# A change to a kernel

A Trainium2 kernel in Tile. Each change is traced through the code before it is run; then its result is given, and at the end why.

## The inputs

From the reference program:

~~~python
D_MODEL = 1024
BATCH = 1
SEQ = 1024
DEPTH = 2
HEAD_DIM = 64
NSA_HEADS = 8
NSA_GROUPS = 2
NSA_HPG = NSA_HEADS // NSA_GROUPS
CMP_BLOCK = 32
CMP_STRIDE = 16
CMP_HIDDEN = 256
SEL_BLOCK = 64
N_SEL = 8
WINDOW = 512
FORCE_BONUS = 1e4
DSA_HEADS = 8
IDX_HEADS = 4
IDX_DIM = 64
DSA_TOPK_MAX = 256
Q_BLOCK = 128
N_BUCKETS = 32
T5_MAX_DIST = 128
N_ATTN_HEADS = NSA_HEADS + DSA_HEADS
LRU_WIDTH = 512
LRU_BLOCKS = 8
LRU_BLOCK_DIM = LRU_WIDTH // LRU_BLOCKS
CONV_WIDTH = 4
LRU_C = 8.0
MLSTM_HEADS = 4
MLSTM_DIM = 128
MLSTM_WIDTH = MLSTM_HEADS * MLSTM_DIM
MLSTM_CHUNK = 64
PLE_DIM = 256
RMS_EPS = 1e-6
NEG = -1e30
N_EVEN = (DEPTH + 1) // 2
N_ODD = DEPTH // 2
NSA_WIDTH = NSA_HEADS * HEAD_DIM
DSA_WIDTH = DSA_HEADS * HEAD_DIM
NSA_KV = NSA_GROUPS * HEAD_DIM
ATTN_SPLITS = (NSA_WIDTH, 6 * NSA_KV, 3 * NSA_HEADS, NSA_WIDTH,
               DSA_WIDTH, HEAD_DIM, HEAD_DIM, IDX_HEADS * IDX_DIM, IDX_DIM, IDX_HEADS, DSA_WIDTH)
ATTN_IN = sum(ATTN_SPLITS)
~~~

The reference program's inputs, by name, type and shape:

~~~text
x: float32 [1, 1024, 1024]
p: float32 [2, 1, 1024, 256]
norm_g: float32 [2, 1024]
final_g: float32 [1024]
ple_w: float32 [2, 256, 1024]
ple_gate_w: float32 [2, 1024, 1024]
t5_table: float32 [32, 16]
attn_w_in: float32 [1, 1024, 3292]
attn_w_out: float32 [1, 1024, 1024]
cmp_pos_k: float32 [1, 32, 64]
cmp_w1_k: float32 [1, 2048, 256]
cmp_w2_k: float32 [1, 256, 64]
cmp_pos_v: float32 [1, 32, 64]
cmp_w1_v: float32 [1, 2048, 256]
cmp_w2_v: float32 [1, 256, 64]
rec_w_in: float32 [1, 1024, 3592]
rec_w_out: float32 [1, 1024, 1024]
lru_conv_w: float32 [1, 4, 512]
lru_conv_b: float32 [1, 512]
lru_wa: float32 [1, 8, 64, 64]
lru_ba: float32 [1, 512]
lru_wx: float32 [1, 8, 64, 64]
lru_bx: float32 [1, 512]
lru_lambda: float32 [1, 512]
mlstm_conv_w: float32 [1, 4, 1024]
mlstm_conv_b: float32 [1, 1024]
mlstm_b_i: float32 [1, 4]
mlstm_b_f: float32 [1, 4]
~~~

## The kernel

This version passes the check below. Parts that the changes do not touch are left out, as marked.

~~~python
import math
from contextlib import ExitStack
import numpy as np
import concourse.bass as bass
import concourse.tile as tile
from concourse import mybir
from concourse._compat import with_exitstack
F32 = mybir.dt.float32
F32R = mybir.dt.float32r
BF = mybir.dt.bfloat16
I32 = mybir.dt.int32
AF = mybir.ActivationFunctionType
OP = mybir.AluOpType
AX = mybir.AxisListType
S = 1024
D = 1024
KT = 8
NT = 8
BIG = 1e30
INF = 3e38
AHEAD, MID = 5, 1
EVAC = 2000
LATE_Z = ()
TINY = 1.1754943508222875e-38
EPS = 1e-6
C_ID, C_W, C_CM, C_FORCE, C_ANY, C_TRI, C_LAST, C_MLC, C_END = 0, 128, 512, 640, 768, 769, 897, 1025, 1153
def rd(ap):
    return ap.bitcast(F32)
@with_exitstack
def trunk_kernel(ctx: ExitStack, tc: tile.TileContext, a, out):
    nc = tc.nc
    T, V, A, G = nc.tensor, nc.vector, nc.scalar, nc.gpsimd
    const = ctx.enter_context(tc.tile_pool(name="const", bufs=1))
    wq = nc.gpsimd
    h1 = ctx.enter_context(tc.tile_pool(name="h1", bufs=8))
    dram = ctx.enter_context(tc.tile_pool(name="dram", bufs=1, space=bass.MemoryType.DRAM))
    def wide(pool, shape, dt=F32, name="wide"):
        return pool.tile(list(shape), dt, name=name, tag="wide")
    def tmp(dt=F32, name="tmp", shape=(128, 512)):
        return tmpp.tile(list(shape), dt, name=name, tag="tmp")
    def mm2(name="mm2"):
        return psum.tile([128, 1024], F32, name=name, tag="mm", bufs=2)
    def mm1(name="mm1"):
        return psum.tile([128, 512], F32, name=name, tag="m1", bufs=3)
    def mmn(name):
        return psum.tile([128, 512], F32, name=name, tag="n1", bufs=1)
    scopes = {}
    def enter(name, **kw):
        scopes[name] = ExitStack()
        return scopes[name].enter_context(tc.tile_pool(name=name, reuse_waits="tile", **kw))
    def leave(*names):
        for n in names:
            scopes.pop(n).close()
    l0 = enter("l0", bufs=1)
    psum = enter("ps0", bufs=1, space=bass.MemoryType.PSUM)
    xp = enter("xp", bufs=1)
    rel = enter("rel", bufs=4)
    wts, stage = enter("wts", bufs=2), 2
    bigp = enter("big", bufs=7)
    small = enter("small", bufs=1)
    tmpp = enter("tmp0", bufs=5)
    def big(dt=F32, name="big", shape=(128, 1024)):
        return bigp.tile(list(shape), dt, name=name, tag="big")
    def key(dt=F32R, name="key"):
        return l0.tile([128, 1024], dt, name=name, tag="key", bufs=5)
    cst = const.tile([128, 128], F32, name="cst")
    cst0 = l0.tile([128, C_TRI - C_W], F32, name="cst0")
    ident = cst[:, C_ID:C_ID + 128]
    gn = const.tile([128, 3, KT], F32, name="gn")
    ones = const.tile([128, 1], F32, name="ones")
    V.memset(ones, 1.0)
    zero = const.tile([128, 1], F32, name="zero")
    V.memset(zero, 0.0)
    junkc = const.tile([128, 1], F32, name="junkc")
    zb = const.tile([128, 1], BF, name="zb")
    V.memset(zb, 0.0)
    lo, hi = slice(0, 64), slice(64, 128)
    def split(h, l, src, eng=V):
        A.activation(h, src, AF.Copy)
        eng.tensor_tensor(l, src, rd(h), op=OP.subtract)
    HALF = (slice(0, 512), slice(512, 1024))
    def square_sum(x, acc):
        sq = tmp(name="sq")
        A.activation(sq, x, AF.Square)
        if acc is None:
            return sq
        V.tensor_tensor(sq, acc, sq, OP.add)
        return sq
    def rstd(acc):
        ps = mmn("ps_ss")
# ... lines 91 to 93 left out
        v = small.tile([128, 3, n], F32, name="rs", bufs=2)
# ... lines 95 to 106 left out
    def halves(pool, name):
        w = [wide(pool, (128, 2, 2, 512), F32R, name) for _ in range(KT // 2)]
        return [(w[k // 2][:, k % 2, 0], w[k // 2][:, k % 2, 1]) for k in range(KT)]
    def scaled(x, g, k, h, l):
        A.activation(h, x, AF.Copy, scale=gn[:, g, k:k + 1])
        V.scalar_tensor_tensor(l, x, gn[:, g, k:k + 1], rd(h), op0=OP.mult, op1=OP.subtract)
    def norms(acc, cols, rows, i):
        c, r = rstd(acc)
        V.tensor_copy(cols[:, i * 4:i * 4 + 4], c)
        A.activation(rows[:, HALF[i]], r, AF.Copy)
    def weights(src, shape, dst=None, space=None):
        a, b = shape
        wh, wl = dst or (wts.tile([128, 1024], F32R, name="wh", tag="wh"),
                         wts.tile([128, 1024], F32R, name="wl", tag="wl"))
        step = max(1, 512 // b)
        for i in range(0, a, step):
            m = min(step, a - i) * b
            w = space or wts.tile([128, 512], F32, name="w", tag="w", bufs=stage)
            wq.dma_start(w[:, :m].rearrange("p (a b) -> p a b", b=b), src[:, i:min(a, i + step)])
            split(wh[:, i * b:i * b + m], wl[:, i * b:i * b + m], w[:, :m], G)
        return [(wh[:, i * b:i * b + b], wl[:, i * b:i * b + b]) for i in range(a)]
    def mm3(ps, wh, wl, xh, xl, first, last):
        T.matmul(ps, wh, xh, start=first, stop=False)
        T.matmul(ps, wh, xl, start=False, stop=False)
        T.matmul(ps, wl, xh, start=False, stop=last)
    def proj(src, X, nk=KT, w=None):
        w = w or weights(src, (nk, 128))
        ps = mm2("ps_proj")
        for c, sl in enumerate(HALF):
            for k in range(nk):
                mm3(ps[:, sl], *w[k], *X[c][k], k == 0, k == nk - 1)
        return ps
    def tokens(X, t, k):
        sl = slice(t % 4 * 128, t % 4 * 128 + 128)
        h, l = X[t // 4][k]
        return h[:, sl], l[:, sl]
    def pair(dt=F32R, n=("kh", "kl")):
        return big(dt, n[0]), big(dt, n[1])
    def times_norm(ps, scale=1.0):
        for sl in HALF:
            t = tmp(name="pn")
            V.scalar_tensor_tensor(t, ps[:, sl], scale, nrow[:, sl], op0=OP.mult, op1=OP.mult)
            yield sl, t
    def stack_q(ps, dst):
        for sl, t in times_norm(ps):
            for e in range(2):
                own, oth = slice(e * 64, e * 64 + 64), slice(64 - e * 64, 128 - e * 64)
                A.activation(dst[e][own, sl], t[own], AF.Copy)
                V.tensor_tensor(dst[e][oth, sl], t[own], rd(dst[e][own, sl]), OP.subtract)
    def stack_k(t, own, kh, kl):
        oth = slice(64 - own.start, 128 - own.start)
        A.activation(kh[own], t[own], AF.Copy)
        A.activation(kh[oth], t[own], AF.Copy)
        V.tensor_tensor(kl[own], t[own], rd(kh[own]), OP.subtract)
        V.tensor_tensor(kl[oth], t[own], rd(kh[own]), OP.subtract)
    def stack_hl(t, own, k):
        oth = slice(64 - own.start, 128 - own.start)
        A.activation(k[own], t[own], AF.Copy)
        V.tensor_tensor(k[oth], t[own], rd(k[own]), OP.subtract)
# ... lines 166 to 168 left out
    wbx = xp.tile([128, 4224], F32R, name="wbx", tag="x")
    wb = []
    ncol = const.tile([128, NT], F32, name="ncol")
    nrow = const.tile([128, S], F32, name="nrow")
    A.activation(ncol[:, :1], zero, AF.Sqrt)
    X = [halves(h1, "x0") for _ in range(2)]
    xin, win = [], []
    def load_x(i, k):
        x = key(F32, "x") if len(xin) < 5 else big(name="x")
        xin.append(x.rearrange("p (a b) -> p a b", a=2))
        nc.sync.dma_start(xin[-1], a["x"][k:k + 2, :, HALF[i]].rearrange("k p s -> p k s"))
    def load_wb(w, n):
        w = w[:, :n * 348].rearrange("p (a b) -> p a b", a=n)
        nc.sync.dma_start(w, a["wb"][:, len(win):len(win) + n, :])
        win.extend(w[:, j] for j in range(n))
    load_x(0, 0)
    for j in range(2):
        load_wb(wts.tile([128, 512], F32, name="w", tag="w", bufs=stage), 1)
    load_x(0, 2)
    load_wb(small.tile([128, 1024], F32, name="wb", tag="bt"), 2)
    load_x(0, 4)
    load_wb(big(name="wb"), 2)
    load_x(0, 6)
    load_wb(big(name="wb"), 2)
# ... lines 193 to 205 left out
    tok = l0.tile([128, NT, 348], F32, name="tok")
# ... lines 207 to 209 left out
        ps = banks[t] if t < 7 else mm2("ps_tok")
# ... lines 211 to 215 left out
    V.tensor_scalar(wi, wi, 0.0625, None, op0=OP.mult)
# ... lines 217 to 221 left out
    ps = proj(a["wa"][2], X)
    ki, kb = pair(), key()
    for sl, t in times_norm(ps):
        stack_k(t, lo, ki[0][:, sl], ki[1][:, sl])
        stack_hl(t, hi, kb[:, sl])
    xall = xp.tile([128, 4224], F32, name="xall", tag="x")
    mall = l0.tile([128, 4224], BF, name="mall")
    xs, ms = {}, {}
    POOL = ()
    for t in range(2, NT):
        n = 128 * (t + 1)
        xs[t] = xall[:, 64 * t * (t + 1) - 384:64 * t * (t + 1) - 384 + n]
        ms[t] = mall[:, 64 * t * (t + 1) - 384:64 * t * (t + 1) - 384 + n]
        for h in range(4):
            for c in range(0, n, 512):
# ... lines 237 to 242 left out
                r = rel.tile([128, 512], F32, name="relu", tag="relu")
# ... lines 244 to 246 left out
                else:
                    e.scalar_tensor_tensor(x, r[:, :m], wi[:, t, h:h + 1], x, op0=OP.mult, op1=OP.add)
        V.tensor_tensor(xs[t][:, n - 128:], xs[t][:, n - 128:], cst0[:, C_CM - C_W:C_CM - C_W + 128], OP.add)
    sm = small.tile([128, 288], F32, name="sm")
    nc.gpsimd.dma_start(sm, a["sm"])
    pos, w2 = sm[:, :32].rearrange("p (a b) -> p a b", a=2), sm[:, 32:288].rearrange("p (a b c) -> p a b c", a=2, b=2)
    t5 = tmp(name="t5", shape=(96, 32))
    nc.sync.dma_start(t5, a["t5"])
    tb = small.tile([96, 16], F32, name="tb")
    tbb = small.tile([97, 16], BF, name="tbb")
    tbp = small.tile([96, 16], BF, name="tbp")
    ohb = small.tile([97, 383], BF, name="ohb")
    nc.gpsimd.dma_start(ohb, a["oh"])
    V.memset(tbb[96:97], BIG)
    V.tensor_tensor(tb, t5[:, 16:], t5[:, :16], OP.subtract)
    for c in range(3):
        V.tensor_copy(tbp, tb)
        V.tensor_copy(tbb[c * 32:c * 32 + 32], tbp[c * 32:c * 32 + 32])
        V.tensor_tensor(tb, tb, tbp, OP.subtract)
    bd = dram.tile([4, 128, 4, 256], F32, name="bd")
    for b in range(0, 8, 2):
        biasn = small.tile([128, 16, 64], F32, name="biasn", tag="bt")
        for d in range(2):
            ps = mm1("ps_b")
            for i in range(32):
                j = (b + d) * 32 + i
                T.matmul(ps[:, i * 16:(i + 1) * 16], ohb[:, 255 - j:383 - j], tbb, start=True, stop=True)
            A.activation(biasn[:, :, d * 32:(d + 1) * 32], ps.rearrange("p (j h) -> p h j", h=16), AF.Copy)
        for g in range(4):
            nc.sync.dma_start(bd[g, :, :, b * 32:b * 32 + 64], biasn[:, g * 4:g * 4 + 4])
    biasc = l0.tile([128, 8, 120], F32, name="biasc")
    G.memset(biasc[:, :, :48], 0.0)
    G.memset(biasc[:, :, 63:], BIG)
    ps = mm1("ps_bc")
    for i in range(15):
        c = i - 8
        T.matmul(ps[:, i * 16:(i + 1) * 16], ohb[:, 96 - 16 * c:224 - 16 * c], tbb, start=True, stop=True)
    A.activation(biasc[:, :, 48:63], ps[:, :240].rearrange("p (j h) -> p h j", h=16)[:, :8], AF.Copy)
    qd = dram.tile([4, NT, 64, 2, 4, 128], F32, name="qd")
    zd = dram.tile([8, 128, S], F32, name="zd")
    ks, kw = [key(), key()], [key(), key()]
    def keys_of_groups(t, dst, sl):
        stack_hl(t, lo, dst[0][:, sl])
        stack_hl(t, hi, dst[1][:, sl])
    act_t = (2, 5, 7)
    thr = const.tile([128, 6], F32, name="thr")
    for t in range(2, NT):
        V.memset(thr[:, t - 2:t - 1], 511.5 - 128 * (t + 1) if t in act_t else 255.5)
    cnt = const.tile([128, 6], F32, name="cnt")
    pre = const.tile([128, 6], I32, name="pre")
    cand = const.tile([128, 6], I32, name="cand")
    ncand = const.tile([128, 6], F32, name="ncand")
    keep = const.tile([128, 6], I32, name="keep")
    junk = xp.tile([128, 1024], mybir.dt.uint8, name="junk")
    junka = xp.tile([128, 1024], mybir.dt.int8, name="junka")
    def count(t, thresh, op, dst):
        n = 128 * (t + 1)
        V.tensor_scalar(junk[:, :n], xs[t], thresh, None, op0=op, op1=OP.add, accum_out=dst)
    for t in range(2, NT):
        count(t, 0.0, OP.is_ge, cnt[:, t - 2:t - 1])
    V.tensor_scalar(pre, cnt, 255.5, -1.0, op0=OP.is_lt, op1=OP.mult)
    for bit in range(30, -1, -1):
        V.tensor_scalar(cand, pre, 1 << bit, None, op0=OP.bitwise_xor)
        V.tensor_scalar(ncand, cand.bitcast(F32), -1.0, None, op0=OP.mult)
        for t in range(2, NT):
            j = slice(t - 2, t - 1)
            if t in act_t:
                A.activation(junka[:, :128 * (t + 1)], xs[t], AF.Sign, bias=ncand[:, j], accum_out=cnt[:, j])
            else:
                count(t, cand[:, j].bitcast(F32), OP.is_ge, cnt[:, j])
        V.tensor_tensor(keep, cnt, thr, OP.is_ge)
        V.copy_predicated(pre, keep, cand)
    kth = const.tile([128, 6], F32, name="kth")
    V.tensor_scalar(ncand, pre.bitcast(F32), -1.0, None, op0=OP.mult)
    V.tensor_tensor(kth, pre.bitcast(F32), ncand, OP.max)
    V.tensor_scalar(kth, kth, TINY, None, op0=OP.is_ge)
    V.tensor_tensor(kth, kth, pre.bitcast(F32), OP.mult)
    for t in range(2, NT):
        j = slice(t - 2, t - 1)
        n = 128 * (t + 1)
        w = small.tile([128, 1024], F32, name="tk", tag="bt")
        V.tensor_scalar(w[:, :n], xs[t], kth[:, j], INF, op0=OP.is_lt, op1=OP.mult)
        V.tensor_tensor_reduce(w[:, :n], w[:, :n], xs[t], 1.0, INF, OP.add, OP.min, kth[:, j])
        count(t, kth[:, j], OP.is_gt, cnt[:, j])
        V.tensor_scalar(cnt[:, j], cnt[:, j], -1.0, 256.0, op0=OP.mult, op1=OP.add)
        V.tensor_scalar(junk[:, :n], xs[t], kth[:, j], None, op0=OP.is_equal)
        rank = w
        V.tensor_tensor_scan(rank[:, :n], junk[:, :n], zero.to_broadcast([128, n]), 0.0, op0=OP.add, op1=OP.max)
        V.scalar_tensor_tensor(rank[:, :n], rank[:, :n], cnt[:, j], junk[:, :n], op0=OP.is_le, op1=OP.mult)
        V.scalar_tensor_tensor(xs[t], xs[t], kth[:, j], rank[:, :n], op0=OP.is_gt, op1=OP.add)
        V.tensor_scalar(ms[t], xs[t], -1.0, -BIG, op0=OP.add, op1=OP.mult)
    def store_q(c, q2, t0, n):
        for i in range(2):
            for e in range(2):
                nc.sync.dma_start(qd[c // 2, t0:t0 + n, :, i, (c % 2) * 2 + e, :].rearrange("t d q -> d t q"),
                                  rd(q2[i][e * 64:e * 64 + 64, :n * 128]).rearrange("d (t q) -> d t q", t=n))
    for c in range(8):
        ps = proj(a["wa"][7 + c], X)
        with tc.high_priority(offset=EVAC):
            for i, (sl, t) in enumerate(times_norm(ps, -0.125)):
                q2 = [tmp(F32R, "qst") for _ in range(2)]
                split(*q2, t, G)
                store_q(c, q2, i * 4, 4)
    def half_proj(ps, c, i, out):
        w = weights(a["wa"][c], (KT, 128))
        for k in range(KT):
            mm3(ps, *w[k], *X[i][k], k == 0, k == KT - 1)
        V.tensor_tensor(out, ps, nrow[:, HALF[i]], OP.mult)
    def z_store(c, sl, t, g):
        A.activation(g, t, AF.Tanh, scale=0.5)
        V.scalar_tensor_tensor(t, g, 1.0, t, op0=OP.add, op1=OP.mult)
        nc.sync.dma_start(zd[c, :, sl], t)
    def z_gate(c):
        if c in LATE_Z:
            ps, t = mm1("ps_z"), tmp(name="zp")
            half_proj(ps, 15 + c, 0, t)
            z_store(c, HALF[0], t, tmp(name="zg"))
        else:
            ps = proj(a["wa"][15 + c], X)
            with tc.high_priority(offset=EVAC):
                for sl, t in times_norm(ps):
                    z_store(c, sl, t, tmp(name="zg"))
# ... lines 369 to 371 left out
    def blocks_of(w, ps):
        src = []
        for g in range(2):
            own = slice(g * 64, g * 64 + 64)
            k2 = big(name="kc2")
            V.tensor_tensor(k2[lo], ps[own], nrow[own], OP.mult)
            A.activation(k2[hi, :1023], k2[lo, 1:], AF.Copy)
            src.append(k2)
        for q in range(2):
            bt = big(name="blk")
            b = bt.rearrange("p (l g c) -> p l g c", l=8, g=2)
            V.memset(b[:, :, :, 63:], 0.0)
            for g in range(2):
                k2 = src[g][:]
                win = bass.AP(tensor=k2.tensor, offset=k2.offset + q * 16, ap=[k2.ap[0], [2, 8], [16, 63]])
                V.tensor_tensor(b[:, :, g, :63], win,
                                pos[:, w, q * 8:q * 8 + 8].unsqueeze(2).to_broadcast([128, 8, 63]), OP.add)
            blk[w].append(bt)
    kcs = l0.tile([128, 128], F32R, name="kcs")
    vc2 = l0.tile([128, 2, 64], F32, name="vc2")
    def compress(w):
        ps = mm1("ps_hid")
        for q in range(4):
            w1 = big(name="w1", shape=(128, 4, 256))
            nc.sync.dma_start(w1, a["w1"][w][:, q * 4:q * 4 + 4, :])
            for i in range(4):
                j = q * 4 + i
                T.matmul(ps[:, :256], blk[w][j // 8][:, (j % 8) * 128:(j % 8) * 128 + 128], w1[:, i],
                         start=j == 0, stop=j == 15)
        hid = tmp(name="hid", shape=(128, 256))
        A.activation(hid, ps[:, :256], AF.Tanh, scale=0.5)
        V.scalar_tensor_tensor(hid, hid, 1.0, ps[:, :256], op0=OP.add, op1=OP.mult)
        pt = mm1("ps_hidt")
        for c in range(2):
            T.transpose(pt[:, c * 128:(c + 1) * 128], hid[:, c * 128:(c + 1) * 128], ident)
        hidt = tmp(name="hidt", shape=(128, 2, 128))
        A.activation(hidt.rearrange("p a b -> p (a b)"), pt[:, :256], AF.Copy, scale=0.5)
        ps = mm1("ps_cmp")
        if w == 0:
            for c in range(2):
                T.matmul(ps[:64, :128], w2[:, 0, c, :], hidt[:, c, :], start=c == 0, stop=c == 1)
            stack_hl(ps[:, :128], lo, kcs)
        else:
            for c in range(2):
                T.matmul(ps[:, :64], hidt[:, c, :], w2[:, 1, c, :], start=c == 0, stop=c == 1)
            for g in range(2):
                A.activation(vc2[lo, g], ps[g * 64:g * 64 + 64, :64], AF.Copy)
                A.activation(vc2[hi, g], ps[g * 64:g * 64 + 64, :64], AF.Copy)
    def first_keys(c, dst):
        ps, t = mm1("ps_kw"), tmp(name="kwp")
        half_proj(ps, c, 0, t)
        keys_of_groups(t, dst, HALF[0])
    blocks_of(0, proj(a["wa"][3], X))
    ps = proj(a["wa"][4], X)
# ... lines 426 to 430 left out
    leave("tmp0", "small", "big", "wts", "rel", "xp", "ps0")
    small = enter("att", bufs=2)
    wts, stage = enter("wfirst", bufs=1, side="right"), 1
    def pieces(src, space=None):
        w = []
        for i in (0, 4):
            v = wts.tile([128, 2, 512], F32R, name="wf", tag="wf", bufs=2)
            w += weights(src[:, i:i + 4], (4, 128), (v[:, 0], v[:, 1]), space if i else None)
        return w
    psum = enter("ps1", bufs=1, space=bass.MemoryType.PSUM)
    wm = cst0[:, :384]
    def scores(t, g, h, q, keys, k0, far, near, scale, vi):
        n = 128 * (t + 1) - k0
        nf = max(0, 128 * (t - 1) - k0)
        L = small.tile([128, 1024], F32, name="L", bufs=6)
        st = small.tile([128, 4], F32, name="st", bufs=8)
        prev = INF
        k = 0
        cut = [0, n] if n <= 512 else [0, min(512, nf), n]
        for c, m in zip(cut, np.diff(cut).tolist()):
            s = psum.tile([128, 512], F32, name="ps_s", tag="s", bufs=3)
            for i in range(2):
                T.matmul(s[:, :m], q[:, i, h, :], keys[:, k0 + c:k0 + c + m], start=i == 0, stop=i == 1)
            for x, y in ((c, min(nf, c + m)), (max(nf, c), c + m)):
                if x >= y:
                    continue
                if x < nf:
                    pen, view = far(x, y)
                else:
                    pen, view = near[:, x - nf:y - nf], lambda v: v
                V.tensor_tensor_reduce(view(L[:, x:y]), view(s[:, x - c:y - c]), pen, 1.0, prev, OP.add, OP.min,
                                       st[:, k:k + 1])
                prev = st[:, k:k + 1]
                k = 1 - k
        A.activation(L[:, :n], L[:, :n], AF.Exp, bias=prev, scale=-1.0, accum_out=st[:, 2:3])
        V.reciprocal(st[:, 3:4], st[:, 2:3])
        if scale is None:
            V.tensor_scalar(L[:, :n], L[:, :n], st[:, 3:4], None, op0=OP.mult)
        else:
            (G if vi < 2 else V).tensor_scalar(L[:, :n], L[:, :n], st[:, 3:4], scale, op0=OP.mult, op1=OP.mult)
        return L
    def transposed(L, t, k0):
        nk = t + 1 - k0 // 128
        ps = []
        for b in range(0, nk, 4):
            m = min(4, nk - b)
            pt = psum.tile([128, 512], F32, name="ps_pt", tag="pt", bufs=3)
            for i in range(m):
                T.transpose(pt[:, i * 128:(i + 1) * 128], L[:, (b + i) * 128:(b + i + 1) * 128], ident)
            p = small.tile([128, 512], F32, name="pt", bufs=4)
            A.activation(p[:, :m * 128], pt[:, :m * 128], AF.Copy)
            ps += [p[:, i * 128:(i + 1) * 128] for i in range(m)]
        return ps
    def weighted(ps, O, d, last):
        h, k0, vi = d["h"], d["k0"], d["vi"]
        rows = slice((h % 2) * 64, (h % 2) * 64 + 64)
        c = h // 2 + (2 if vi == 4 else 0)
        cols = slice(c * 128, c * 128 + 128)
        for i, p in enumerate(ps):
            T.matmul(O[rows, cols], tok[:, k0 // 128 + i, vi * 64:vi * 64 + 64], p, start=False, stop=last and i == len(ps) - 1,
                     skip_group_check=True)
    def compressed(g, t, q):
        s = psum.tile([128, 512], F32, name="ps_c", tag="c", bufs=1)
# ... lines 494 to 497 left out
        pc = small.tile([128, 4, 64], F32, name="pc")
        st = small.tile([128, 4, 4], F32, name="stc")
# ... lines 500 to 504 left out
        A.activation(pc, pc, AF.Exp, scale=-1.0)
# ... lines 506 to 516 left out
        else:
            V.tensor_tensor(pc, pc, bc(st[:, 2]), OP.mult)
            V.scalar_tensor_tensor(pc, pc, TINY, pc, op0=OP.is_ge, op1=OP.mult)
            w = small.tile([128, 160], F32, name="imp")
# ... lines 521 to 530 left out
        pt = psum.tile([128, 512], F32, name="ps_ct", tag="c", bufs=1)
        for i in range(2):
            T.transpose(pt[:, i * 128:(i + 1) * 128], pc[:, 2 * i:2 * i + 2].rearrange("p h c -> p (h c)"), ident)
        p = small.tile([128, 256], F32, name="pct", bufs=1)
# ... lines 535 to 538 left out
    bias = {}
    def load(p, t):
        u = Block()
        u.t, u.p, u.q = t, p, {}
        for g in (p, 2 + p):
            u.q[g] = small.tile([128, 2, 4, 128], F32R, name="q", bufs=4)
            for e in range(2):
                nc.sync.dma_start(rd(u.q[g][e * 64:e * 64 + 64]), qd[g, t])
            if g not in bias:
                bias[g] = small.tile([128, 4, 256], F32, name="bias", bufs=4)
                nc.sync.dma_start(bias[g], bd[g])
        u.z = small.tile([128, 4, 128], F32, name="z")
        for i, c in enumerate((2 * p, 4 + 2 * p)):
            nc.sync.dma_start(u.z[:, 2 * i:2 * i + 2], zd[c:c + 2, :, t * 128:(t + 1) * 128].rearrange("c d s -> d c s"))
        return u
    def prepare(u):
        t, g = u.t, u.p
        n = 128 * (t + 1)
        nf = max(0, 128 * (t - 1))
        nn = n - nf
        blocks = lambda x: x.rearrange("p (b c) -> p b c", c=64)
        same = lambda v: v
        u.cmp, sel = compressed(g, t, u.q[g])
        k0 = max(0, t - 4) * 128
        w0 = 0 if t >= 4 else 128
        win, chosen, dsa = [], [], []
        for h in range(4):
            mul = lambda b: gate[:, t, (g * 4 + h) * 3 + b:(g * 4 + h) * 3 + b + 1]
            near = bias[g][:, h, 256 - nn:]
            win.append(dict(g=g, h=h, keys=kw[g], k0=k0, near=near, scale=mul(2), vi=2 + g,
                            far=lambda x, y: (wm[:, w0 + x:w0 + y], same)))
            def sel_mask(near=near):
                nm = small.tile([128, 256], F32, name="nm", bufs=3)
                G.tensor_tensor(blocks(nm[:]), blocks(near),
                                sel[:, nf // 64:n // 64].unsqueeze(2).to_broadcast([128, 4, 64]), op=OP.add)
                return nm
            if sel is None:
                more = dict(near=near, far=lambda x, y: (zero.to_broadcast([128, y - x]), same))
            else:
                more = dict(near=sel_mask, far=lambda x, y: (
                    sel[:, x // 64:y // 64].unsqueeze(2).to_broadcast([128, (y - x) // 64, 64]), blocks))
            chosen.append(dict(g=g, h=h, keys=ks[g], k0=0, scale=mul(1), vi=g, **more))
            near = bias[2 + g][:, h, 256 - nn:]
            def top_mask(near=near):
                nm = small.tile([128, 256], F32, name="nm", bufs=3)
                G.tensor_tensor(nm, near, ms[t][:, nf:n], op=OP.add)
                return nm
            dsa.append(dict(g=2 + g, h=h, keys=kb, k0=0, near=top_mask if t >= 2 else near, scale=None, vi=4,
                            far=lambda x, y: (ms[t][:, x:y], same)))
        u.heads = [x for wd in zip(win, dsa) for x in wd] + chosen
        for d in u.heads:
            d["t"], d["q"] = t, u.q[d["g"]]
    def begin(u):
        u.O = psum.tile([128, 512], F32, name="ps_o", tag="o", bufs=1)
        T.matmul(u.O, zb.to_broadcast([128, 128]), zb.to_broadcast([128, 512]), start=True, stop=False, skip_group_check=True)
        for e in (lo, hi):
            T.matmul(u.O[e, :256], vc2[e, u.p, :], u.cmp[e, :], start=False, stop=False, skip_group_check=True)
    Y = [{}, {}]
    def finish(u):
        c, p = u.t // 4, u.p
        sl = slice(u.t % 4 * 128, u.t % 4 * 128 + 128)
        y = small.tile([128, 4, 128], F32, name="y")
        V.scalar_tensor_tensor(y, u.O.rearrange("p (a b) -> p a b", a=4), 0.5, u.z, op0=OP.mult, op1=OP.mult)
        for i, k in enumerate((2 * p, 4 + 2 * p)):
            if k not in Y[c]:
                Y[c][k] = wide(h1, (128, 2, 2, 512), F32R, "y")
            h, l = Y[c][k][:, :, 0, sl], Y[c][k][:, :, 1, sl]
            A.activation(h, y[:, 2 * i:2 * i + 2], AF.Copy)
            G.tensor_tensor(l, y[:, 2 * i:2 * i + 2], rd(h), op=OP.subtract)
    def attention():
        fw = pieces(a["wa"][6], small.tile([128, 512], F32, name="fill", bufs=1))
        order = [(p, t) for t in range(NT) for p in range(2)]
        with tc.high_priority(offset=1000):
            blocks = [load(*order[i]) for i in range(2)]
        prepare(blocks[0])
        units = [(u, k) for u in range(len(order)) for k in range(12)]
        pend = {}
        def projections():
            w = fw
            todo = [(kw, 6, 1), (ks, 5, 1)] + [(None, 15 + c, 1) for c in LATE_Z]
            for n, (kind, c, i) in enumerate(todo):
                ps = psum.tile([128, 512], F32, name="ps_fill", tag="pt", bufs=3)
                t = small.tile([128, 512], F32, name="fill", bufs=1)
                for k in range(KT):
                    mm3(ps, *w[k], *X[i][k], k == 0, k == KT - 1)
                    if k < KT - 1:
                        yield
                V.tensor_tensor(t, ps, nrow[:, HALF[i]], OP.mult)
                if kind is None:
                    z_store(c - 15, HALF[i], t, ps)
                else:
                    keys_of_groups(t, kind, HALF[i])
                w = pieces(a["wa"][todo[n + 1][1]] if n + 1 < len(todo) else a["wo"][0, 0])
                yield
            nonlocal_w.append(w)
        nonlocal_w = []
        fill = projections()
        def mask(j):
            if j < len(units):
                i, k = units[j]
                d = blocks[i].heads[k]
                if callable(d["near"]):
                    d["near"] = d["near"]()
        mask(0)
        mask(1)
        for j in range(len(units) + AHEAD):
            if j >= 2:
                next(fill, None)
            if j < len(units):
                i, k = units[j]
                mask(j + 2)
                pend[j] = scores(**blocks[i].heads[k])
                if k == 1 and i + 1 < len(order):
                    if i:
                        blocks.append(load(*order[i + 1]))
                    prepare(blocks[i + 1])
            b = j - AHEAD + MID
            if 0 <= b < len(units):
                i, k = units[b]
                d = blocks[i].heads[k]
                pend[b] = transposed(pend[b], d["t"], d["k0"])
            c = j - AHEAD
            if 0 <= c:
                i, k = units[c]
                u = blocks[i]
                d = u.heads[k]
                if k == 0:
# ... lines 666 to 670 left out
    first = attention()
    wq = nc.sync
    leave("ps1", "att", "l0")
    h2 = ctx.enter_context(tc.tile_pool(name="h2", bufs=8, reuse_waits="tile"))
    Y = [[(Y[c][k // 2 * 2][:, k % 2, 0], Y[c][k // 2 * 2][:, k % 2, 1]) for k in range(KT)] for c in range(2)]
    def sub_layer_end(l, Y, xin, consume, first=None):
        x1 = [halves(h2, "x1") for c in range(2)]
        for c in range(KT):
            ps = proj(a["wo"][l, c], Y, w=first if c == 0 else None)
            for i, sl in enumerate(HALF):
                xr = tmp(name="xr")
                nc.sync.dma_start(xr, xin[c][:, sl])
                V.tensor_tensor(xr, ps[:, sl], xr, OP.add)
                split(*x1[i][c], xr)
        pe = ple.tile([128, 2, 2, 2, 512], F32R, name="pe")
        P = [[(pe[:, c, k, 0], pe[:, c, k, 1]) for k in range(2)] for c in range(2)]
# ... lines 687 to 694 left out
        def gated(c, i, ps, pp):
            sl = HALF[i]
            x = xo[c][:, sl]
            A.activation(x, ps, AF.Sigmoid)
            V.tensor_tensor(x, pp, x, OP.mult)
            V.tensor_tensor(x, x, rd(x1[i][c][0]), OP.add)
            V.tensor_tensor(x, x, rd(x1[i][c][1]), OP.add)
            accs[i] = square_sum(x, accs[i])
        def embed(pp, w, i):
            for k in range(2):
                mm3(pp, *w[k], *P[i][k], k == 0, k == 1)
        def gate_sum(ps, w, i):
            for k in range(KT):
                mm3(ps, *w[k], *x1[i][k], k == 0, k == KT - 1)
        def embed_weights(c):
            v = ple.tile([128, 2, 256], F32R, name="wple", bufs=2)
            return weights(a["plew"][l, c], (2, 128), (v[:, 0], v[:, 1]))
        held = {}
        def hold(c):
            dst = None
            if c < 6:
                v = wide(h1, (128, 2, 1024), F32R, "wg")
                dst = v[:, 0], v[:, 1]
            v = ple.tile([128, 2, 256], F32R, name="wheld", bufs=4)
            held[c] = weights(a["plew"][l, c], (2, 128), (v[:, 0], v[:, 1])), weights(a["gatew"][l, c], (KT, 128), dst)
# ... lines 720 to 738 left out
    xd = dram.tile([KT, 128, S], F32, name="xd")
    X = []
    def next_layer(i, x, acc):
        X.append(halves(h2, "x1n"))
        for c in range(KT):
            nc.sync.dma_start(xd[c, :, HALF[i]], x[c][:, HALF[i]])
            scaled(x[c][:, HALF[i]], 1, c, *X[i][c])
        norms(acc, ncol, nrow, i)
    wts, stage = enter("wts", bufs=2), 2
# ... lines 748 to 750 left out
    small = enter("small", bufs=2)
# ... lines 752 to 755 left out
    small = enter("small", bufs=2)
    vx = l1.tile([128, NT, 4, 129], F32, name="vx")
    G.memset(vx[:, :, :, 128:], 1.0)
    lif = l1.tile([128, NT, 8], F32, name="lif")
    rb = [[], []]
    for grp, k, m in ((0, 0, 3), (0, 3, 3), (0, 6, 2), (1, 0, 4), (1, 4, 4)):
        dst = None
# ... lines 763 to 777 left out
    cst1 = l1.tile([128, C_END - C_TRI], F32, name="cst1")
    nc.sync.dma_start(cst1, a["cst"][:, C_TRI:])
    vec = l1.tile([128, 3, 4], F32, name="vec")
    nc.sync.dma_start(vec, a["vecs"])
    cw = l1.tile([128, 12, 5], F32, name="cw")
    nc.sync.dma_start(cw[:, :4], a["convc"])
    nc.sync.dma_start(cw[:, 4:], a["convd"])
    bif = l1.tile([128, 8], F32, name="bif")
    nc.sync.dma_start(bif, bass.AP(tensor=a["bif"].tensor, offset=a["bif"].offset, ap=[[0, 128], [1, 8]]))
# ... lines 787 to 801 left out
    QK = 0.25 * 128 ** -0.5
    N32 = NT * 4
    lf = l1.tile([128, NT, 4], F32, name="lf")
    li = l1.tile([128, NT, 4], F32, name="li")
# ... lines 806 to 816 left out
    for sl in HALF:
        row.append(tmp(name="row"))
# ... lines 819 to 821 left out
    bm = l1.tile([128, 2, N32], F32, name="bm")
    ps = mm1("ps_bm")
    T.matmul(ps[:, :N32], cst1[:, C_TRI - C_TRI:C_TRI - C_TRI + 128], flat(lf), start=True, stop=True)
    V.tensor_copy(bm[:, 0], ps[:, :N32])
    ps = mm1("ps_m")
# ... lines 827 to 829 left out
    ps = mm1("ps_last")
    T.matmul(ps[:, :2 * N32], cst1[:, C_LAST - C_TRI:C_LAST - C_TRI + 128], flat(bm), start=True, stop=True)
    lastv = l1.tile([128, 2, N32], F32, name="lastv")
    V.tensor_copy(flat(lastv), ps[:, :2 * N32])
    b_, m_, bl_, ml_ = bm[:, 0], bm[:, 1], lastv[:, 0], lastv[:, 1]
    gt = l1.tile([128, 6, N32], F32, name="gt")
    PREV, U, AS, WK, KEEP, EMN = range(6)
    mp = l1.tile([128, N32], F32, name="mp")
# ... lines 838 to 849 left out
    def rec(dt=F32, name="rec"):
        return l1.tile([128, 512], dt, name=name, tag="rec", bufs=4)
    def conv(ps, c, half, x):
        w = tmp(name="cin", shape=(128, 515))
        if half:
            V.tensor_tensor(w, ps[:, 509:], nrow[:, 509:], OP.mult)
        else:
            V.memset(w[:, :3], 0.0)
            V.tensor_tensor(w[:, 3:], ps[:, :512], nrow[:, :512], OP.mult)
        A.activation(x, w[:, 3:], AF.Identity, bias=cw[:, c, 4:5], scale=cw[:, c, 3:4])
        for i in range(3):
            V.scalar_tensor_tensor(x, w[:, i:i + 512], cw[:, c, i:i + 1], x, op0=OP.mult, op1=OP.add)
        return x
    s8 = softplus_of_minus(vec[:, 2], l1.tile([128, 5, 4], F32, name="spl"))
    V.tensor_scalar(s8, s8, -8.0, None, op0=OP.mult)
    V.tensor_scalar(vec[:, 1], vec[:, 1], 0.5, None, op0=OP.mult)
    v = l1.tile([128, 2, 1024], F32R, name="gws")
# ... lines 867 to 871 left out
        ps = proj(a["ra"][c], X)
        for half, sl in enumerate(HALF):
# ... lines 874 to 900 left out
    C = l1.tile([128, 4, 129], F32, name="C")
    ht = [wide(h1, (128, 2, S), F32, "ht") for _ in range(2)]
    ht = [ht[c // 2][:, c % 2] for c in range(4)]
    for t in range(NT):
        sl = slice(t * 128, (t + 1) * 128)
# ... lines 906 to 910 left out
        e = small.tile([128, 512], F32, name="e", tag="e")
# ... lines 912 to 917 left out
        V.scalar_tensor_tensor(e, pS, QK, e, op0=OP.mult, op1=OP.mult)
        num = small.tile([128, 4, 129], F32, name="num")
# ... lines 920 to 936 left out
        d = small.tile([128, 2, 4], F32, name="den")
# ... lines 938 to 947 left out
        if t < NT - 1:
# ... lines 949 to 951 left out
            kw_ = small.tile([128, 512], F32, name="kw", tag="e")
# ... lines 953 to 962 left out
    Y = [[], []]
# ... lines 964 to 982 left out
    def finish_all(i, x, acc):
        _, r = rstd(acc)
        for c in range(KT):
            o = x[c][:, HALF[i]]
            V.scalar_tensor_tensor(o, o, gn[:, 2, c:c + 1], r, op0=OP.mult, op1=OP.mult)
            nc.sync.dma_start(out[c][:, HALF[i]], o)
    tmpp = enter("tmp3", bufs=6)
    ple = enter("ple", bufs=1)
    small = enter("small", bufs=2)
    sub_layer_end(1, Y, xd, finish_all)
    leave("small", "ple", "tmp3", "ps2", "wts")
_NAMES = ["x", "p", "gn", "cst", "oh", "sm", "t5", "wa", "wb", "w1", "wo", "plew", "gatew",
          "ra", "rb", "convc", "convd", "gates", "vecs"]
def _constants():
# ... lines 997 to 1015 left out
    bucket = np.where(n < 16, n, np.minimum(large, 31))
    oh = np.zeros((97, 383), np.float32)
    for i, d in enumerate(dist):
        oh[[96] if d < 0 else [bucket[i], 32 + bucket[i], 64 + bucket[i]], i] = 1.0
    return c, oh
def _layout(i):
    o = {}
    tiles = lambda w: w.reshape(-1, 128, w.shape[-1])
    chunks = lambda w: np.ascontiguousarray(
        w.reshape(w.shape[0] // 128, 128, w.shape[1] // 128, 128).transpose(2, 1, 0, 3))
    vec = lambda v: v.reshape(-1, 128).T
    o["x"] = tiles(i["x"][0].T)
    o["p"] = np.stack([i["p"][l, 0].T.reshape(2, 128, S) for l in range(2)])
    o["gn"] = np.stack([vec(i["norm_g"][0]), vec(i["norm_g"][1]), vec(i["final_g"])], 1)
    o["cst"], o["oh"] = _constants()
    w = i["attn_w_in"][0]
    cols = lambda s, n: w[:, s:s + n]
    o["wa"] = chunks(np.concatenate([cols(2456, 256), cols(2712, 64), cols(2328, 64), cols(512, 256), cols(768, 128),
                                     cols(1024, 128), cols(0, 512), cols(1816, 512), cols(1304, 512),
                                     cols(2780, 512)], 1))
    wb = np.concatenate([cols(896, 128), cols(1152, 128), cols(2392, 64), cols(1280, 24), cols(2776, 4)], 1)
    o["wb"] = tiles(wb).transpose(1, 0, 2)
    o["w1"] = np.stack([i["cmp_w1_k"][0], i["cmp_w1_v"][0]]).reshape(2, 16, 128, 256).transpose(0, 2, 1, 3)
    sm = np.zeros((128, 288), np.float32)
    sm[:, :32] = np.stack([i["cmp_pos_k"][0], i["cmp_pos_v"][0]]).reshape(2, 16, 128).transpose(2, 0, 1).reshape(128, 32)
    sm[:, 32:] = np.stack([i["cmp_w2_k"][0], i["cmp_w2_v"][0]]).reshape(2, 2, 128, 64).transpose(2, 0, 1, 3).reshape(128, 256)
    o["sm"] = sm
    o["t5"] = np.concatenate([np.tile(i["t5_table"], (3, 1)), np.tile(i["t5_table"][31], (96, 1))], 1)
    o["wo"] = np.stack([chunks(i["attn_w_out"][0]), chunks(i["rec_w_out"][0])])
    o["plew"] = np.stack([chunks(i["ple_w"][l]) for l in range(2)])
    o["gatew"] = np.stack([chunks(i["ple_gate_w"][l]) for l in range(2)])
    w = i["rec_w_in"][0]
    o["ra"] = chunks(np.concatenate([cols(0, 512), cols(1024, 1024), cols(512, 512), cols(2568, 1024)], 1))
    o["rb"] = tiles(cols(2048, 520)).transpose(1, 0, 2)
    o["convc"] = np.concatenate([i["lru_conv_w"][0], i["lru_conv_b"]], 0).reshape(5, 4, 128).transpose(2, 1, 0)
    o["convd"] = np.concatenate([i["mlstm_conv_w"][0], i["mlstm_conv_b"]], 0).reshape(5, 8, 128).transpose(2, 1, 0)
    gw = np.stack([i["lru_wa"][0], i["lru_wx"][0]])
    bd = np.zeros((2, 4, 2, 64, 2, 64), np.float32)
    for q in range(2):
        bd[:, :, q, :, q, :] = gw.reshape(2, 4, 2, 64, 64)[:, :, q]
    o["gates"] = bd.reshape(2, 4, 128, 128).transpose(2, 0, 1, 3)
    o["vecs"] = np.stack([vec(i["lru_ba"][0]), vec(i["lru_bx"][0]), vec(i["lru_lambda"][0])], 1)
    o["bif"] = np.concatenate([i["mlstm_b_i"][0], i["mlstm_b_f"][0]])[None]
    return {k: np.ascontiguousarray(v, np.float32) for k, v in o.items()}
def kernel(**inputs):
# ... lines 1061 to 1064 left out
    for name, arr in _layout({k: np.asarray(v) for k, v in inputs.items()}).items():
        arrays[f"in_{name}_dram"] = arr
        aps[name] = nc.dram_tensor(f"in_{name}_dram", arr.shape, mybir.dt.from_np(arr.dtype), kind="ExternalInput").ap()
    out = nc.dram_tensor("out_0_dram", (KT, 128, S), F32, kind="ExternalOutput").ap()
# ... lines 1069 to 1074 left out
~~~

## The check

Each version is built for the chip and then run in the instruction-level simulator with its race detector on. The run must end, and the outputs must be finite and agree with the reference within bounds. A version can fail by a data race, a semaphore race, a deadlock, NaN or inf, wrong values, a read of memory that it has not written, or a refusal by the build. The simulator fills memory that was never written with NaN and refuses most reads of bytes that still belong to an earlier tile. Tile gives a tile its slot at its first write; tiles of one tag take their slots in the order in which the code first writes them, while other ready work may be reordered; a deadlock over slots is found when the kernel is built.

## Change 1, to the kernel above

~~~diff
--- before.py
+++ after.py
@@ -20,6 +20,8 @@
 INF = 3e38
 AHEAD, MID = 5, 1
 EVAC = 2000
+LOAD, PREP = 1, 5
+GAP = 6
 LATE_Z = ()
 TINY = 1.1754943508222875e-38
 EPS = 1e-6
@@ -55,8 +57,8 @@
     psum = enter("ps0", bufs=1, space=bass.MemoryType.PSUM)
     xp = enter("xp", bufs=1)
     rel = enter("rel", bufs=4)
+    bigp = enter("big", bufs=7)
     wts, stage = enter("wts", bufs=2), 2
-    bigp = enter("big", bufs=7)
     small = enter("small", bufs=1)
     tmpp = enter("tmp0", bufs=5)
     def big(dt=F32, name="big", shape=(128, 1024)):
@@ -72,8 +74,6 @@
     zero = const.tile([128, 1], F32, name="zero")
     V.memset(zero, 0.0)
     junkc = const.tile([128, 1], F32, name="junkc")
-    zb = const.tile([128, 1], BF, name="zb")
-    V.memset(zb, 0.0)
     lo, hi = slice(0, 64), slice(64, 128)
     def split(h, l, src, eng=V):
         A.activation(h, src, AF.Copy)
@@ -255,7 +255,7 @@
     tb = small.tile([96, 16], F32, name="tb")
     tbb = small.tile([97, 16], BF, name="tbb")
     tbp = small.tile([96, 16], BF, name="tbp")
-    ohb = small.tile([97, 383], BF, name="ohb")
+    ohb = small.tile([97, 2, 383], BF, name="ohb", tag="bt")
     nc.gpsimd.dma_start(ohb, a["oh"])
     V.memset(tbb[96:97], BIG)
     V.tensor_tensor(tb, t5[:, 16:], t5[:, :16], OP.subtract)
@@ -263,24 +263,19 @@
         V.tensor_copy(tbp, tb)
         V.tensor_copy(tbb[c * 32:c * 32 + 32], tbp[c * 32:c * 32 + 32])
         V.tensor_tensor(tb, tb, tbp, OP.subtract)
-    bd = dram.tile([4, 128, 4, 256], F32, name="bd")
-    for b in range(0, 8, 2):
-        biasn = small.tile([128, 16, 64], F32, name="biasn", tag="bt")
-        for d in range(2):
-            ps = mm1("ps_b")
-            for i in range(32):
-                j = (b + d) * 32 + i
-                T.matmul(ps[:, i * 16:(i + 1) * 16], ohb[:, 255 - j:383 - j], tbb, start=True, stop=True)
-            A.activation(biasn[:, :, d * 32:(d + 1) * 32], ps.rearrange("p (j h) -> p h j", h=16), AF.Copy)
-        for g in range(4):
-            nc.sync.dma_start(bd[g, :, :, b * 32:b * 32 + 64], biasn[:, g * 4:g * 4 + 4])
+    bd = dram.tile([16, 384], F32, name="bd")
+    ps = mm1("ps_b")
+    T.matmul(ps[:16, :383], tbb, ohb[:, 1], start=True, stop=True)
+    brow = tmp(name="brow", shape=(16, 384))
+    A.activation(brow[:, :383], ps[:16, :383], AF.Copy)
+    nc.sync.dma_start(bd[:, :383], brow[:, :383])
     biasc = l0.tile([128, 8, 120], F32, name="biasc")
     G.memset(biasc[:, :, :48], 0.0)
     G.memset(biasc[:, :, 63:], BIG)
     ps = mm1("ps_bc")
     for i in range(15):
         c = i - 8
-        T.matmul(ps[:, i * 16:(i + 1) * 16], ohb[:, 96 - 16 * c:224 - 16 * c], tbb, start=True, stop=True)
+        T.matmul(ps[:, i * 16:(i + 1) * 16], ohb[:, 0, 96 - 16 * c:224 - 16 * c], tbb, start=True, stop=True)
     A.activation(biasc[:, :, 48:63], ps[:, :240].rearrange("p (j h) -> p h j", h=16)[:, :8], AF.Copy)
     qd = dram.tile([4, NT, 64, 2, 4, 128], F32, name="qd")
     zd = dram.tile([8, 128, S], F32, name="zd")
@@ -288,33 +283,39 @@
     def keys_of_groups(t, dst, sl):
         stack_hl(t, lo, dst[0][:, sl])
         stack_hl(t, hi, dst[1][:, sl])
-    act_t = (2, 5, 7)
-    thr = const.tile([128, 6], F32, name="thr")
-    for t in range(2, NT):
-        V.memset(thr[:, t - 2:t - 1], 511.5 - 128 * (t + 1) if t in act_t else 255.5)
+    ACT_T = ((2, 7), (2, 5, 7))
+    thr = const.tile([128, 2, 6], F32, name="thr")
+    for i, act in enumerate(ACT_T):
+        for t in range(2, NT):
+            V.memset(thr[:, i, t - 2:t - 1], 511.5 - 128 * (t + 1) if t in act else 255.5)
     cnt = const.tile([128, 6], F32, name="cnt")
     pre = const.tile([128, 6], I32, name="pre")
     cand = const.tile([128, 6], I32, name="cand")
     ncand = const.tile([128, 6], F32, name="ncand")
     keep = const.tile([128, 6], I32, name="keep")
-    junk = xp.tile([128, 1024], mybir.dt.uint8, name="junk")
+    junk = xp.tile([128, 1024], BF, name="junk")
     junka = xp.tile([128, 1024], mybir.dt.int8, name="junka")
-    def count(t, thresh, op, dst):
-        n = 128 * (t + 1)
-        V.tensor_scalar(junk[:, :n], xs[t], thresh, None, op0=op, op1=OP.add, accum_out=dst)
+    def count(x, thresh, op, dst):
+        V.tensor_scalar(junk[:, :x.shape[1]], x, thresh, None, op0=op, op1=OP.add, accum_out=dst)
+    xu = {}
     for t in range(2, NT):
-        count(t, 0.0, OP.is_ge, cnt[:, t - 2:t - 1])
+        if t not in ACT_T[0]:
+            n = 128 * (t + 1)
+            xu[t] = rel.tile([128, 1024], BF, name="xu", tag="relu")[:, :n]
+            V.tensor_copy(xu[t], xs[t].bitcast(BF).rearrange("p (n e) -> p n e", e=2)[:, :, 1])
+    for t in range(2, NT):
+        count(xs[t], 0.0, OP.is_ge, cnt[:, t - 2:t - 1])
     V.tensor_scalar(pre, cnt, 255.5, -1.0, op0=OP.is_lt, op1=OP.mult)
     for bit in range(30, -1, -1):
         V.tensor_scalar(cand, pre, 1 << bit, None, op0=OP.bitwise_xor)
         V.tensor_scalar(ncand, cand.bitcast(F32), -1.0, None, op0=OP.mult)
         for t in range(2, NT):
             j = slice(t - 2, t - 1)
-            if t in act_t:
+            if t in ACT_T[bit < 16]:
                 A.activation(junka[:, :128 * (t + 1)], xs[t], AF.Sign, bias=ncand[:, j], accum_out=cnt[:, j])
             else:
-                count(t, cand[:, j].bitcast(F32), OP.is_ge, cnt[:, j])
-        V.tensor_tensor(keep, cnt, thr, OP.is_ge)
+                count(xs[t] if bit < 16 else xu[t], cand[:, j].bitcast(F32), OP.is_ge, cnt[:, j])
+        V.tensor_tensor(keep, cnt, thr[:, int(bit < 16)], OP.is_ge)
         V.copy_predicated(pre, keep, cand)
     kth = const.tile([128, 6], F32, name="kth")
     V.tensor_scalar(ncand, pre.bitcast(F32), -1.0, None, op0=OP.mult)
@@ -327,7 +328,7 @@
         w = small.tile([128, 1024], F32, name="tk", tag="bt")
         V.tensor_scalar(w[:, :n], xs[t], kth[:, j], INF, op0=OP.is_lt, op1=OP.mult)
         V.tensor_tensor_reduce(w[:, :n], w[:, :n], xs[t], 1.0, INF, OP.add, OP.min, kth[:, j])
-        count(t, kth[:, j], OP.is_gt, cnt[:, j])
+        count(xs[t], kth[:, j], OP.is_gt, cnt[:, j])
         V.tensor_scalar(cnt[:, j], cnt[:, j], -1.0, 256.0, op0=OP.mult, op1=OP.add)
         V.tensor_scalar(junk[:, :n], xs[t], kth[:, j], None, op0=OP.is_equal)
         rank = w
@@ -388,7 +389,9 @@
                                 pos[:, w, q * 8:q * 8 + 8].unsqueeze(2).to_broadcast([128, 8, 63]), OP.add)
             blk[w].append(bt)
     kcs = l0.tile([128, 128], F32R, name="kcs")
-    vc2 = l0.tile([128, 2, 64], F32, name="vc2")
+    vc2 = l0.tile([128, 2, 128], F32, name="vc2")
+    G.memset(vc2[lo, :, 64:], 0.0)
+    G.memset(vc2[hi, :, :64], 0.0)
     def compress(w):
         ps = mm1("ps_hid")
         for q in range(4):
@@ -415,10 +418,10 @@
             for c in range(2):
                 T.matmul(ps[:, :64], hidt[:, c, :], w2[:, 1, c, :], start=c == 0, stop=c == 1)
             for g in range(2):
-                A.activation(vc2[lo, g], ps[g * 64:g * 64 + 64, :64], AF.Copy)
-                A.activation(vc2[hi, g], ps[g * 64:g * 64 + 64, :64], AF.Copy)
+                A.activation(vc2[lo, g, :64], ps[g * 64:g * 64 + 64, :64], AF.Copy)
+                A.activation(vc2[hi, g, 64:], ps[g * 64:g * 64 + 64, :64], AF.Copy)
     def first_keys(c, dst):
-        ps, t = mm1("ps_kw"), tmp(name="kwp")
+        ps, t = mm1("ps_kw"), small.tile([128, 512], F32, name="kwp", tag="bt")
         half_proj(ps, c, 0, t)
         keys_of_groups(t, dst, HALF[0])
     blocks_of(0, proj(a["wa"][3], X))
@@ -428,7 +431,7 @@
     first_keys(6, kw)
     compress(1)
     first_keys(5, ks)
-    leave("tmp0", "small", "big", "wts", "rel", "xp", "ps0")
+    leave("tmp0", "small", "wts", "big", "rel", "xp", "ps0")
     small = enter("att", bufs=2)
     wts, stage = enter("wfirst", bufs=1, side="right"), 1
     def pieces(src, space=None):
@@ -546,7 +549,8 @@
                 nc.sync.dma_start(rd(u.q[g][e * 64:e * 64 + 64]), qd[g, t])
             if g not in bias:
                 bias[g] = small.tile([128, 4, 256], F32, name="bias", bufs=4)
-                nc.sync.dma_start(bias[g], bd[g])
+                nc.sync.dma_start(bias[g], bass.AP(tensor=bd.tensor, offset=bd.offset + g * 4 * 384 + 127,
+                                                     ap=[[-1, 128], [384, 4], [1, 256]]))
         u.z = small.tile([128, 4, 128], F32, name="z")
         for i, c in enumerate((2 * p, 4 + 2 * p)):
             nc.sync.dma_start(u.z[:, 2 * i:2 * i + 2], zd[c:c + 2, :, t * 128:(t + 1) * 128].rearrange("c d s -> d c s"))
@@ -590,9 +594,7 @@
             d["t"], d["q"] = t, u.q[d["g"]]
     def begin(u):
         u.O = psum.tile([128, 512], F32, name="ps_o", tag="o", bufs=1)
-        T.matmul(u.O, zb.to_broadcast([128, 128]), zb.to_broadcast([128, 512]), start=True, stop=False, skip_group_check=True)
-        for e in (lo, hi):
-            T.matmul(u.O[e, :256], vc2[e, u.p, :], u.cmp[e, :], start=False, stop=False, skip_group_check=True)
+        T.matmul(u.O[:, :256], vc2[:, u.p], u.cmp, start=True, stop=False, skip_group_check=True)
     Y = [{}, {}]
     def finish(u):
         c, p = u.t // 4, u.p
@@ -609,7 +611,7 @@
         fw = pieces(a["wa"][6], small.tile([128, 512], F32, name="fill", bufs=1))
         order = [(p, t) for t in range(NT) for p in range(2)]
         with tc.high_priority(offset=1000):
-            blocks = [load(*order[i]) for i in range(2)]
+            blocks = [load(*order[0])]
         prepare(blocks[0])
         units = [(u, k) for u in range(len(order)) for k in range(12)]
         pend = {}
@@ -628,8 +630,11 @@
                     z_store(c - 15, HALF[i], t, ps)
                 else:
                     keys_of_groups(t, kind, HALF[i])
+                for _ in range(GAP):
+                    yield
                 w = pieces(a["wa"][todo[n + 1][1]] if n + 1 < len(todo) else a["wo"][0, 0])
-                yield
+                for _ in range(GAP):
+                    yield
             nonlocal_w.append(w)
         nonlocal_w = []
         fill = projections()
@@ -648,9 +653,9 @@
                 i, k = units[j]
                 mask(j + 2)
                 pend[j] = scores(**blocks[i].heads[k])
-                if k == 1 and i + 1 < len(order):
-                    if i:
-                        blocks.append(load(*order[i + 1]))
+                if k == LOAD and i + 1 < len(order):
+                    blocks.append(load(*order[i + 1]))
+                if k == PREP and i + 1 < len(order):
                     prepare(blocks[i + 1])
             b = j - AHEAD + MID
             if 0 <= b < len(units):
@@ -668,8 +673,8 @@
                 if k == 11:
                     finish(u)
         return nonlocal_w[0]
+    wq = nc.sync
     first = attention()
-    wq = nc.sync
     leave("ps1", "att", "l0")
     h2 = ctx.enter_context(tc.tile_pool(name="h2", bufs=8, reuse_waits="tile"))
     Y = [[(Y[c][k // 2 * 2][:, k % 2, 0], Y[c][k // 2 * 2][:, k % 2, 1]) for k in range(KT)] for c in range(2)]
@@ -1017,7 +1022,7 @@
     oh = np.zeros((97, 383), np.float32)
     for i, d in enumerate(dist):
         oh[[96] if d < 0 else [bucket[i], 32 + bucket[i], 64 + bucket[i]], i] = 1.0
-    return c, oh
+    return c, np.stack([oh, oh[:, ::-1]], 1)
 def _layout(i):
     o = {}
     tiles = lambda w: w.reshape(-1, 128, w.shape[-1])
~~~

### Trace

1. The diff, in order.
- Adds constants LOAD=1, PREP=5, GAP=6.
- Pool `big` opens before `wts`. The `leave` order changes to match.
- `zb` is removed.
- `ohb` becomes [97,2,383] BF in tag "bt".
- `bd` becomes [16,384], filled by one matmul, one copy and one DMA.
- `thr` becomes [128,2,6]. `junk` becomes BF. Four `xu` tiles are added in tag "relu". `count` takes an AP.
- `vc2` becomes [128,2,128] with zeroed blocks.
- `kwp` moves to tag "bt".
- Bias loads use a hand-built AP.
- `begin` is one start matmul over 256 columns.
- Loads, `prepare` and the fill are retimed. `wq = nc.sync` moves before attention.
- `_constants` returns the table and its mirror.

2. Pools. They open as l0, ps0, xp, rel, big, wts, small, tmp0 and close as tmp0, small, wts, big, rel, xp, ps0. The order is last-in first-out.

3. `ohb`. It takes 2*383*2 = 1532 bytes inside a 4096-byte "bt" slot, bufs=1. Tag order is wb, ohb, tk (six times), kwp (twice). All reads of ohb (ps_b and ps_bc) stand before the first tk write, and nothing that releases ohb needs a tk tile. The DMA casts F32 to BF from gpsimd, where the Trainium skill allows casts. `np.stack(..., 1)` gives (97,2,383), the tile's shape.

4. Is the new bias the old one? The old value at [p, head, j] was F[255-j+p], with F the table row. The new row holds bd[h,m] = F[382-m]. The load reads m = 127-p+c, so F[255+p-c]. At p=127,c=0 m is 0; at p=0,c=255 m is 382, so the unwritten column 383 is never read. Row g*4+e matches `g * 4` with step 384. The matmul output is 16 x 383 fp32 = 1532 bytes, one bank. `brow` is 1536 bytes in a 2048-byte tmp slot. Both DMAs touch the Tile tile `bd`, so the read is ordered behind the write. One doubt remains: `bd.tensor` is taken without `[:]`, whereas `k2` used `src[g][:]`. Tiles do accept AP methods directly (`cand.bitcast`, `bt.rearrange`), but the attribute itself is not shown.

5. `xu`. Tiles t=3,4,5,6 are four, rel has bufs=4, and 1024 BF is 2048 bytes, equal to a relu slot. `bitcast(BF)` with `[:, :, 1]` takes the upper half of each little-endian word. Is the count exact for bits 30..16? For pre=0, cand has zero low bits, so x >= cand exactly when the truncated x is. For pre=-1, cand has low bits all ones (0xBFFFFFFF at bit 30); a negative x satisfies it exactly when its upper magnitude is at most cand's, and truncation keeps that. Both signs agree.

6. Thresholds. For bit>=16 the ACT set is (2,7) and t=5 uses 255.5 with a plain count. For bit<16 t=5 uses 511.5-768 with Sign. `thr[:, int(bit < 16)]` picks the same row as `ACT_T[bit < 16]`. `xu[t]` is read only for t outside (2,7), and each is written.

7. `junk` in BF holds only 0 and 1, exact. The accumulator goes to `cnt` in F32. The scan reads BF and writes F32 rank. Would a low-precision check object? The accumulated destination is F32, and before the change the elementwise output was even uint8.

8. `vc2`. Output rows below 64 need vc2[hi,:,:64]=0 and rows above need vc2[lo,:,64:]=0; the two memsets give exactly that. The other two blocks come from the activations in `compress(1)`. Both halves of `u.cmp` were already operands before, so the zero products stay finite.

9. `begin` no longer writes columns 256:512. Who does? Heads with vi==4 give c=2,3 over both row halves. The Trainium skill's PSUM page says a start matmul clears the bits of the whole 2 KiB bank on the quadrants written, here all four. The first dsa matmul therefore overwrites and later ones add. Rows are 64 partitions, whole quadrants. Could a dsa matmul overtake `begin`, whose columns it does not overlap? Tile tracks dependencies per bank and gives two TensorE instructions queue order. Every column is written before `finish` reads.

10. Unit timing. `load(i+1)` is at k=1 of every unit, i=0 included, so blocks[1] exists at j=1. `prepare(i+1)` is at k=5 and the first mask of the next unit is at k=10. The pct tile has bufs=1. `prepare(i+1)` at j=12i+5 stands before `begin(i)` in the same trip. If the left-out end of `compressed` returns that tile, its new write waits for `begin(i)`, which needs only cmp(i) and finish(i-1). That is no cycle. The z slot of unit i-1 frees at finish, k=4 of unit i, which does not need the waiting z DMA.

11. Fill. Each entry takes 7+6+6 = 19 yields, 38 in all, beginning at j=2. kw's second half is written at about j=9 and ks's at about j=28. Columns 512 and up are first read at t=4, j=96. `nonlocal_w` is filled near j=40, before return. No PSUM tile is held over the GAP yields. The weight DMAs on sync are F32 to F32.

12. kwp is 2048 bytes in "bt", after the last tk. No cycle.

13. Space while `l0` and `att` are open. l0: 20480+2564+11136+8448+3840+512+1024 = 48004. h1: 65536. const: about 5088 padded. att: 24576+256+8192+16384+16384+4096+2048+128+1280+1024+3072+2048+4096 = 83584. wfirst: 8192+2048 = 10240. The sum is about 212452 against about 212992. Growth here is near 512 bytes (vc2). Tiles on left-out lines of `compressed` and any separate gate tile are unseen, so the total cannot be closed; the printed part fits narrowly. In the first phase the printed part is about 211.7 thousand bytes, with ohb's removal partly paying for junk and vc2.

14. Weighing. No value, order or lifetime fault follows from the printed lines. The riskiest new access is the accumulation into columns 256:512 of `u.O`, closed by the `start=True` matmul over all 128 partitions that clears the bank's bits. What remains is the narrow SBUF margin and the builder's view of `bd.tensor`; both would show as a refusal. The forecast is a pass.

Verdict before the run: it passes the check (chance of passing: 76 in 100).

### Result

The version was refused by the build.

~~~text
ValueError: I-2956: neuron-cc cannot compile the DMA traced at kernel.py:552. Its source access pattern on bd_974 is [[-1, 128], [384, 4], [1, 256]] ([step, count] in elements, after Bass reshaped it to match the other side), starting at element 127. Dim 0 has a step of -1, and only a later dim may step backwards through DRAM. Issue one DMA for each step of dim 0, or copy in forward order and reorder afterwards (a matmul with a flipped identity reverses the partitions of finite values).
  line 1076, in kernel: r = run_bass_kernel_spmd(nc, [arrays], core_ids=[0])
~~~

## Trying a fix

The message refuses the source of the bias load in `load` (line 552): on `bd` it is [[-1, 128], [384, 4], [1, 256]] from element 127, and dim 0 may not step backwards through DRAM. The element 127 is the offset for g=0. Step -1 comes from the change's hand-built AP: partition p has to start at 127-p in the mirrored row, and partitions are dim 0. Of this pattern, step 4 of the trace checked only those indices and doubted `bd.tensor`. The repair tried here gives partition p the values at 127-p+c with a forward step. With one copy of the row per partition at pitch 384, that start is p*384+127-p, a step of 383. Reversing the last dim over an unmirrored row would also step legally, but would break its contiguous runs. No other printed DMA steps backwards.

~~~diff
--- before.py
+++ after.py
@@ -264,10 +264,10 @@
         V.tensor_copy(tbb[c * 32:c * 32 + 32], tbp[c * 32:c * 32 + 32])
         V.tensor_tensor(tb, tb, tbp, OP.subtract)
-    bd = dram.tile([16, 384], F32, name="bd")
+    bd = dram.tile([16, 128, 384], F32, name="bd")
     ps = mm1("ps_b")
     T.matmul(ps[:16, :383], tbb, ohb[:, 1], start=True, stop=True)
     brow = tmp(name="brow", shape=(16, 384))
     A.activation(brow[:, :383], ps[:16, :383], AF.Copy)
-    nc.sync.dma_start(bd[:, :383], brow[:, :383])
+    nc.sync.dma_start(bd[:, :, :383], brow[:, :383].unsqueeze(1).to_broadcast([16, 128, 383]))
     biasc = l0.tile([128, 8, 120], F32, name="biasc")
     G.memset(biasc[:, :, :48], 0.0)
@@ -550,6 +550,6 @@
             if g not in bias:
                 bias[g] = small.tile([128, 4, 256], F32, name="bias", bufs=4)
-                nc.sync.dma_start(bias[g], bass.AP(tensor=bd.tensor, offset=bd.offset + g * 4 * 384 + 127,
-                                                     ap=[[-1, 128], [384, 4], [1, 256]]))
+                nc.sync.dma_start(bias[g], bass.AP(tensor=bd.tensor, offset=bd.offset + g * 4 * 128 * 384 + 127,
+                                                     ap=[[383, 128], [128 * 384, 4], [1, 256]]))
         u.z = small.tile([128, 4, 128], F32, name="z")
         for i, c in enumerate((2 * p, 4 + 2 * p)):
~~~

All three source steps are now positive: 383, 49152 and 1. Copy p is read at columns 127-p to 382-p, always within the 383 written, so the values match and column 383 stays unread. No SBUF or PSUM size changes; DRAM grows to 16*128*384 words. The write has 2048 runs, 128 per engine over 16 engines. The risks are the builder's handling of the broadcast source and a later fault hidden by this refusal. A pass is likelier than not. Chance of passing: 80 in 100.

The patched version passed the check.

The run confirms that the build takes the broadcast write and the load with a 383 step, and that the values agree; the patched version was not run on a chip. The patch cures the fault: no source dim steps backwards. It keeps the single bias matmul but gives up the small table: `bd` holds 16*128*384 = 786432 words, above the 4*128*4*256 = 524288 before the change. No other printed DMA needs mending.

## Why change 1 failed

The deciding rule comes from the builder's message: neuron-cc takes a backward step through DRAM only in a later dim of the pattern, never in dim 0. The refusal concerns the form of the pattern, since every address it names was in range. Before the change the load was the plain slice `bd[g]` of a [4, 128, 4, 256] tile, whose partitions step forward by 1024 elements.

On a chip. The build refuses this version, so no program exists and nothing reaches a chip.

The trace in hindsight. Step 4 went wrong. It proved that the pattern names the right values, with ends at 0 and 382, but never asked whether a DMA may take a negative step in dim 0, although the -1 stands in the printed line. The operand's legality was narrowed to whether `bd.tensor` exists without `[:]`. That doubt was misplaced, since the patched version keeps `bd.tensor` and `bd.offset` and passes.

Step 14 then named the accumulation into `u.O` as the riskiest new access and carried only the `bd.tensor` and space doubts as possible refusals. The old load was a plain `bd[g]`, and this hand-built pattern was the one printed DMA form with a reversed leading dim. That contrast was visible in the diff. Knowing that it is refused takes the builder's rule, which the message supplies. The index arithmetic of step 4 and the fill timing of step 11 hold.

To carry over. When a change replaces a plain DMA slice with a hand-built access pattern on DRAM, check the sign of the step in dim 0 as well as the addresses: by the message, only a later dim may step backwards through DRAM.
